# A change to a kernel

A Trainium2 kernel in Tile. Each change is traced through the code before it is run; then its result is given, and at the end why.

## The inputs

From the reference program:

~~~python
D_MODEL = 1024
BATCH = 1
SEQ = 256
DEPTH = 2
HEAD_DIM = 64
ROPE_THETA = 10000.0
A_Q_HEADS = 8
A_KV_HEADS = 2
A_WINDOW = 128
A_BLOCK = 128
B_Q_HEADS = 8
B_Q_RANK = 256
B_IDX_HEADS = 8
B_IDX_DIM = HEAD_DIM
B_TOPK_MAX = 256
B_QBLOCK = 128
C_HEADS = 16
C_BLOCK = 256
C_TOPK = 3
C_QCHUNK = 16
D_FF = 4 * D_MODEL
N_EVEN = (DEPTH + 1) // 2
N_ODD = DEPTH // 2
DN_ALPHA = (2 * DEPTH) ** 0.25
DN_BETA = (8 * DEPTH) ** -0.25
LN_EPS = 1e-5
RMS_EPS = 1e-6
AB_WIDTHS = (A_Q_HEADS * HEAD_DIM, A_KV_HEADS * HEAD_DIM, A_KV_HEADS * HEAD_DIM,
             B_Q_RANK, HEAD_DIM, HEAD_DIM, B_IDX_DIM, B_IDX_HEADS)
AB_IN_WIDTH = sum(AB_WIDTHS)
AB_MIX_WIDTH = (A_Q_HEADS + B_Q_HEADS) * HEAD_DIM
C_WIDTH = C_HEADS * HEAD_DIM
kernel_name = "hybrid_swa_dsa_moba_deepnorm_adaln"
_drawn_inputs = setup_inputs
def setup_inputs(seed: int = 0) -> dict:
    key = jax.random.key(seed)
    ks = jax.random.split(key, 20)
    f32 = jnp.float32
    n = lambda k, shp, s: jax.random.normal(k, shp, f32) * s
    D = D_MODEL
    return {
        "x": n(ks[0], (BATCH, SEQ, D), 1.0),
        "c": n(ks[1], (BATCH, D), 1.0),
        "positions": jnp.broadcast_to(jnp.arange(SEQ, dtype=jnp.int32)[None, :], (BATCH, SEQ)),
        "ab_w_in": n(ks[2], (N_EVEN, D, AB_IN_WIDTH), D ** -0.5),
        "ab_q_norm": 1.0 + n(ks[3], (N_EVEN, B_Q_RANK), 0.02),
        "ab_w_uq": n(ks[4], (N_EVEN, B_Q_RANK, B_Q_HEADS * HEAD_DIM), B_Q_RANK ** -0.5),
        "ab_w_uiq": n(ks[5], (N_EVEN, B_Q_RANK, B_IDX_HEADS * B_IDX_DIM), B_Q_RANK ** -0.5),
        "ab_sinks": n(ks[6], (N_EVEN, A_Q_HEADS), 1.0),
        "ab_w_out": n(ks[7], (N_EVEN, AB_MIX_WIDTH, D), AB_MIX_WIDTH ** -0.5 * DN_BETA),
        "c_w_in": n(ks[8], (N_ODD, D, 3 * C_WIDTH), D ** -0.5),
        "c_w_out": n(ks[9], (N_ODD, C_WIDTH, D), C_WIDTH ** -0.5 * DN_BETA),
        "ada_w": n(ks[10], (DEPTH, 2, D, 3 * D), 0.1 * D ** -0.5),
        "ada_b": n(ks[11], (DEPTH, 2, 3 * D), 0.02),
        "ln_g": 1.0 + n(ks[12], (DEPTH, 2, D), 0.02),
        "ln_b": n(ks[13], (DEPTH, 2, D), 0.02),
        "mlp_w1": n(ks[14], (DEPTH, D, D_FF), D ** -0.5),
        "mlp_w2": n(ks[15], (DEPTH, D_FF, D), D_FF ** -0.5 * DN_BETA),
    }
def setup_inputs(seed=0):
    import zlib
    import numpy as np
    out = dict(_drawn_inputs(seed))
    spreads = {}
    factors = {'ab_q_norm': 8.0, 'ab_sinks': 8.0}
    for name, (base, spread) in spreads.items():
        noise = np.random.default_rng([zlib.crc32(name.encode()), seed]).standard_normal(out[name].shape)
        drawn = base * np.exp(spread * noise) if base else spread * noise
        out[name] = __import__('jax').numpy.asarray(drawn.astype(out[name].dtype))
    for name, factor in factors.items():
        out[name] = (out[name] * factor).astype(out[name].dtype)
    return out
~~~

## The kernel

This version passes the check below. Parts that the changes do not touch are left out, as marked.

~~~python
import math
from contextlib import ExitStack, contextmanager
import numpy as np
import concourse.bass as bass
import concourse.mybir as mybir
import concourse.tile as tile
from concourse._compat import with_exitstack
from concourse.masks import make_identity
F32 = mybir.dt.float32
BF16 = mybir.dt.bfloat16
F32R = mybir.dt.float32r
I32 = mybir.dt.int32
AF = mybir.ActivationFunctionType
ALU = mybir.AluOpType
P = 128
D = 1024
KT = 8
NB = 2
HD = 64
ALPHA = 4 ** 0.25
LN_EPS = 1e-5
RMS_EPS = 1e-6
NEG = -1e30
SENT = -3e38
BIG = 3e38
NTOP = 64
IW_SCALE = 8 ** -0.5 * 64 ** -0.5
S_ADAB, S_LNG, S_LNB, S_QN, S_SINK, S_INV, S_C, S_END = 0, 96, 128, 160, 162, 170, 202, 210
NRAW = 4
NSPLIT = 6
SPLITS_LATER, ADA_LATER, ROWS_LATER = 200, 300, 0
LATER = {("ci", 0, 0): -1000, ("ci", 0, 1): -1000, ("co", 1, 1): -300, ("wo", 2, 0): 400, ("ada", 1, 5): 500, "cM1": 30, "cO011": -300, "cO100": 100, "wO010": 30, "wO110": -40, "wY10": -80}
X_STEPS = ({8: 4, 9: 4}, 13), ({i: 1 for i in range(3, 11)}, 12)
BESIDE = {"a0": [2, 2, 2, 2], "a1": [2, 2, 2, 2], "b0": [2, 2, 2, 2], "c10": [3, 1, 1, 1]}
def cw_parts(value, bits, count):
    parts, rest = [], value
    for _ in range(count):
        e = math.floor(math.log2(abs(rest)))
        q = 2.0 ** (e - bits + 1)
        c = math.floor(rest / q) * q
        parts.append(c)
        rest -= c
    return parts
@with_exitstack
def trunk(ctx: ExitStack, tc, c, x, pos, small, ln, ada, w_g, w_g1, w_uq, w_out, c_in, c_out, w1, w2, out):
    nc = tc.nc
    const = ctx.enter_context(tc.tile_pool(name="const", bufs=1))
    wp = ctx.enter_context(tc.tile_pool(name="wp", bufs=NRAW))
    sp = ctx.enter_context(tc.tile_pool(name="sp", bufs=NSPLIT))
    hp = ctx.enter_context(tc.tile_pool(name="hp", bufs=1))
    work = ctx.enter_context(tc.tile_pool(name="work", bufs=1))
    psum = ctx.enter_context(tc.tile_pool(name="psum", bufs=1, space=bass.MemoryType.PSUM))
    def pa(name):
        return psum.tile([P, 512], F32, name=name, tag="a", bufs=2)
    def pb(name):
        return psum.tile([P, 512], F32, name=name, tag="b", bufs=2)
    def pc(name):
        return psum.tile([P, 512], F32, name=name, tag="c", bufs=2)
    def pd(name):
        return psum.tile([P, 512], F32, name=name, tag="d", bufs=2)
    def col(shape, name, bufs=4, dtype=F32):
        return work.tile(shape, dtype, name=name, tag=name, bufs=bufs)
    def by_tensor(key):
        return key[0] == "ada" and (key[1], key[2] // 8) in ((0, 1), (1, 0))
    @contextmanager
    def later(n):
        if not n:
            yield
            return
        at = tc.cur_priority
        tc.cur_priority = at + n
        yield
        tc.cur_priority = at + (tc.cur_priority - at - n)
    def ada_ss(i):
        return [("ada", i, k) for k in range(8)]
    def ada_g(i):
        return [("ada", i, 8 + j) for j in range(4)]
    plan = [tuple(int(n) if n.isdigit() else n for n in key.split("_")) for key in (
        "g_0 g1_0 ada_0_2 ada_0_3 g_1 g1_1 ada_0_4 ada_0_5 g_2 g1_2 ada_0_6 ada_0_7 g_3 g1_3 "
        "uq ada_0_8 ada_0_9 ada_0_10 ada_0_11 wo_0 ada_1_0 ada_1_1 ada_1_2 wo_1 ada_1_3 ada_1_4 wo_2 "
        "ada_1_5 ada_1_6 wo_3 ada_1_7"
    ).split()]
    def mlp_plan(l, more, room):
        more, p = list(more), [("w1", l, 0)]
        for i in range(16):
            p += [("w1", l, j) for j in {13: (14, 15), 14: ()}.get(i, (i + 1,)) if j < 16] + [("w2", l, i)]
            take = room[i]
            p += more[:take]
            more = more[take:]
        assert not more
        return p
    plan += mlp_plan(0, ada_g(1) + ada_ss(2) + ada_g(2) + ada_ss(3)[:6], [0, 0] + 6 * [2] + 2 * [1] + 4 * [2] + [0, 0])
    plan += [("ci", j) for j in range(8)] + ada_ss(3)[6:7] + [("ci", 8), ("ci", 9)] + ada_ss(3)[7:] + [("ci", 10), ("ci", 11)]
    plan += [("co", j) for j in range(4)]
    plan += mlp_plan(1, ada_g(3), [0, 0] + 4 * [1] + 10 * [0])
    place = {key: i for i, key in enumerate(plan)}
    source = {"ada": lambda i, o: ada[i, o], "g": lambda k: w_g[k], "g1": lambda k: w_g1[k], "uq": lambda: w_uq,
              "wo": lambda j: w_out[j], "ci": lambda j: c_in[j], "co": lambda j: c_out[j],
              "w1": lambda l, i: w1[l, i], "w2": lambda l, i: w2[l, i]}
    raw, parts, state = {}, {}, {"next": 0, "taken": 0, "half": 0, "critical": None, "rows": None, "copied": None, "columns": None}
    def direct():
        return sum(key[0] in ("g", "g1") for key in plan[state["taken"]:state["next"] + 1])
    def fill():
        while state["next"] < len(plan) and state["next"] < state["taken"] + NRAW + direct():
            key = plan[state["next"]]
            src = source[key[0]](*key[1:])
            if key[0] in ("g", "g1"):
                cuts, tag = ((0, 712, 1424), "wl") if key[0] == "g" else ((0, 1024), "wh")
                parts[key] = []
                for lo, hi in zip(cuts, cuts[1:]):
                    t = sp.tile([P, 1024], F32, name="w_" + key[0], tag=tag)[:, :hi - lo]
                    nc.sync.dma_start(t, src[:, lo:hi])
                    parts[key].append(t)
                state["next"] += 1
                if key == ("g1", 0):
                    load_early(1)
                continue
            t = wp.tile([P, 2048], F32, name="w_" + "_".join(map(str, key)), tag="w")
            if key[:2] == ("ada", 0) and key[2] < 8:
                for j in range(2):
                    nc.sync.dma_start(t[:, j * D:(j + 1) * D], src[:, j * D:(j + 1) * D])
            else:
                nc.sync.dma_start(t[:, :src.shape[1]], src)
            raw[key] = t
            state["next"] += 1
    def split(dh, dl, src):
        nc.scalar.copy(dh, src)
        return nc.vector.tensor_sub(dl, src, dh.bitcast(F32))
    def take():
        key = plan[state["taken"]]
        w = raw.get(key)
        if w is None:
            pass
        elif key[0] == "uq":
            parts[key] = [w[:, :1024], w[:, 1024:]]
        elif by_tensor(key):
            with later(ROWS_LATER):
                ada_rows(key, w)
        elif key[0] == "ada":
            j = state["half"]
            with later(LATER.get(key, ADA_LATER)):
                state["half"] = ada_product(key, j, w[:, j * D:(j + 1) * D])
            if state["half"]:
                return
        else:
            cuts = (0, 1024, 2048)
            parts[key] = []
            for part, (lo, hi) in enumerate(zip(cuts, cuts[1:])):
                if key in (("w1", 0, 0), ("w1", 1, 0), ("w2", 0, 15)):
                    wh, wl = (work.tile([P, 1024], F32R, name=n, tag="q4", bufs=5) for n in ("wh", "wl"))
                elif key in (("wo", 0), ("co", 0)):
                    if lo == 0:
                        wide = [t.rearrange("p k q -> p (k q)") for t in new_hT()]
                    wh, wl = wide[0][:, lo:hi], wide[1][:, lo:hi]
                else:
                    wh = sp.tile([P, 1024], F32R, name="wh", tag="wh")[:, :hi - lo]
                    wl = sp.tile([P, 1024], F32R, name="wl", tag="wl")[:, :hi - lo]
                half = (*key, part)
                with later(LATER.get(half, SPLITS_LATER)):
                    split(wh, wl, w[:, lo:hi])
                parts[key].append((wh, wl))
        state["taken"] += 1
        fill()
    def beside(count=1):
        while count > 0 and state["taken"] < len(plan):
            key = plan[state["taken"]]
            if key[0] != "ada" and key not in [("wo", j) for j in range(4)]:
                break
            count -= (key[0] == "ada") * (1 + by_tensor(key))
            take()
    def need(key):
        while place[key] >= state["taken"]:
            take()
        if by_tensor(key):
            ada_columns()
            ada_end()
        return parts.get(key)
    def ahead(count):
        while count and state["taken"] < len(plan):
            if plan[state["taken"]][0] != "ada":
                count -= 1
            take()
    def mm3(ps, a, b, start, stop):
        nc.tensor.matmul(ps, a[0], b[0], start=start, stop=False)
        nc.tensor.matmul(ps, a[0], b[1], start=False, stop=False)
        nc.tensor.matmul(ps, a[1], b[0], start=False, stop=stop)
    crow = work.tile([1, 1040], F32, name="crow", tag="vv", bufs=2)[:, :D]
    nc.sync.dma_start(crow, c)
    sm = const.tile([P, S_END], F32, name="sm")
    nc.sync.dma_start(sm, small)
    posi = const.tile([P, NB], I32, name="posi")
    nc.sync.dma_start(posi, pos)
    early = {}
    def load_early(k):
        for j in range(2):
            early[k, j] = work.tile([P, D], F32, name="early", tag="q4", bufs=5)
            nc.sync.dma_start(early[k, j], ada[0, k, :, j * D:(j + 1) * D])
    xt = []
    for b in range(NB):
        t = const.tile([P, D], F32, name=f"x{b}")
# ... lines 201 to 204 left out
    ones = work.tile([1, 1040], F32, name="ones", tag="vv", bufs=2)[:, :P]
    nc.gpsimd.memset(ones, 1.0)
    cB = const.tile([P, D], F32, name="cB")
    for h in range(2):
        ps = pa("ps_c")
        nc.tensor.matmul(ps, ones, crow[:, h * 512:(h + 1) * 512], start=True, stop=True)
        nc.scalar.activation(cB[:, h * 512:(h + 1) * 512], ps, AF.Silu)
    cT = const.tile([P, KT], F32, name="cT")
    nc.scalar.activation(cT, sm[:, S_C:S_C + KT], AF.Silu)
    ident = const.tile([P, P], F32, name="ident")
    make_identity(nc, ident)
    four = const.tile([P, 1], F32, name="four")
    nc.vector.tensor_reduce(out=four, in_=ident[:, ::32], op=ALU.add, axis=mybir.AxisListType.X)
    identb = const.tile([P, P], BF16, name="identb")
    nc.gpsimd.tensor_copy(identb, ident)
    mA = const.tile([P, 256], F32, name="mA")
    mC = const.tile([P, 256], F32, name="mC")
# ... lines 222 to 229 left out
    sel = const.tile([24, KT, P], BF16, name="sel")
# ... lines 231 to 234 left out
    mhalf = const.tile([P, 1], F32, name="mhalf")
    nc.gpsimd.memset(mhalf, -0.5)
    def rsqrt(dst, src):
        state["pow"] = nc.gpsimd.tensor_tensor(out=dst, in0=src, in1=mhalf, op=ALU.pow)
    nsink = const.tile([P, 8], F32, name="nsink")
    nc.gpsimd.tensor_scalar(nsink, sm[:, S_SINK:S_SINK + 8], -1.0, None, op0=ALU.mult)
    mods = [const.tile([P, 24], F32, name=f"mod{i}") for i in range(4)]
    facA = [const.tile([P, KT], F32, name=f"facA{i}") for i in range(4)]
    facB = [const.tile([P, KT], F32, name=f"facB{i}") for i in range(4)]
    def ada_bias(key, j):
        _, i, o = key
        ch = o + 8 * j if o < 8 else 2 * o + j
        return mods[i][:, ch:ch + 1], sm[:, S_ADAB + 24 * i + ch:S_ADAB + 24 * i + ch + 1]
    def ada_product(key, j, w):
        junk = work.tile([P, D], BF16, name="junk", tag="junk", bufs=1)
        m, bias = ada_bias(key, j)
        state[key, j] = nc.vector.tensor_tensor_reduce(out=junk, in0=w, in1=cB, scale=1.0, scalar=bias,
                                                       op0=ALU.mult, op1=ALU.add, accum_out=m)
        if j == 1:
            ada_factors(key)
        return 1 - j
    def behind(what, m):
        if what in state:
            tc.add_manual_dep(m.ins, state[what].ins.name, mybir.DependencyInfo(
                mybir.DependencyClass.NoSync, mybir.DependencyReason.DATA))
    def in_turn(m):
        behind("turn", m)
        state["turn"] = m
    def ada_rows(key, w):
        ada_columns()
        ps = pa("ps_ada")
        for k in range(KT):
            g = slice(32 * (k % 4), 32 * (k % 4 + 1))
            in_turn(nc.tensor.matmul(ps[g, :256], cT[:, k:k + 1].to_broadcast([P, 32]),
                                     w[:, 256 * k:256 * (k + 1)], start=k < 4, stop=k >= 4))
        state["rows"] = key, ps
    def ada_copy():
        if state["rows"] is None:
            return
        (key, ps), state["rows"] = state["rows"], None
        rows = work.tile([P, 512], F32, name="adarows", tag="r2", bufs=8)[:, :256]
        behind("exp", nc.scalar.copy(rows, ps[:, :256]))
        state["copied"] = key, ps, rows
    def ada_columns():
        ada_end()
        ada_copy()
        if state["copied"] is None:
            return
        (key, ps, rows), state["copied"] = state["copied"], None
        for j in range(2):
            in_turn(nc.tensor.matmul(ps[:, 256 + j:257 + j], rows[:, j * P:(j + 1) * P], four, start=True, stop=True))
        state["columns"] = key, ps
    def ada_end():
        if state["columns"] is None:
            return
        (key, ps), state["columns"] = state["columns"], None
        _, i, o = key
        a, z, step = (o, o + 9, 8) if o < 8 else (2 * o, 2 * o + 2, 1)
        behind("least", nc.vector.tensor_add(mods[i][:, a:z:step], ps[:, 256:258],
                                             sm[:, S_ADAB + 24 * i + a:S_ADAB + 24 * i + z:step]))
        ada_factors(key)
    done = set()
    def ada_factors(key):
        _, i, o = key
        done.add((i, o))
        if o < 8 and (i == 0 or (i, o ^ 1) in done):
            a, z = (o, o + 1) if i == 0 else (o & 6, (o & 6) + 2)
            m = mods[i]
            if i == 0:
                nc.vector.tensor_scalar_add(facA[0][:, a:z], m[:, 8 + a:8 + z], 1.0)
            else:
                g = sm[:, S_LNG + 8 * (i - 1) + a:S_LNG + 8 * (i - 1) + z]
                bb = sm[:, S_LNB + 8 * (i - 1) + a:S_LNB + 8 * (i - 1) + z]
                nc.vector.scalar_tensor_tensor(facA[i][:, a:z], in0=m[:, 8 + a:8 + z], scalar=1.0, in1=g,
                                               op0=ALU.add, op1=ALU.mult)
                nc.vector.scalar_tensor_tensor(facB[i][:, a:z], in0=m[:, 8 + a:8 + z], scalar=1.0, in1=bb,
                                               op0=ALU.add, op1=ALU.mult)
                nc.vector.tensor_add(facB[i][:, a:z], facB[i][:, a:z], m[:, a:z])
    def row_bcast(cols, name):
# ... lines 314 to 320 left out
        ps = pc("ps_bt")
        nc.tensor.matmul(ps[:24, :P], pt.rearrange("p q k -> p (q k)"), identb, start=True, stop=True)
        rows = work.tile([24, P], BF16, name="bcrows", tag="bcrows", bufs=2)
        nc.scalar.copy(rows, ps[:24, :P])
        r = const.tile([P, D], F32, name=name, tag=name, bufs=1)
        for h in range(2):
            ps = pc("ps_bc")
            for j in range(4):
                nc.tensor.matmul(ps[:, j * P:(j + 1) * P], sel[:, 4 * h + j], rows, start=True, stop=True)
            nc.scalar.copy(r[:, h * 512:(h + 1) * 512], ps)
        return r
    def gate_row(i):
        need(("ada", i, 11))
        gc = col([P, KT], "gcol", 2)
        nc.vector.tensor_scalar_add(gc, mods[i][:, 16:24], 1.0)
        return row_bcast(gc, "gateB")
    def ln_rows(i):
        t = [const.tile([P, D], F32, name=n, tag=n, bufs=1) for n in ("lngB", "lnbB")]
        for j in range(2):
            nc.sync.dma_start(t[j], ln[j, i:i + 1].to_broadcast([P, D]))
        return t
    def new_hT():
        return [hp.tile([P, KT, 256], F32R, name=n, tag=n) for n in ("hTh", "hTl")]
    def modulate(src, b, i, hT):
        for h in range(2):
            ps = pc("ps_mod")
            for j in range(4):
                k = 4 * h + j
                nc.tensor.transpose(ps[:, j * P:(j + 1) * P], src[:, k * P:(k + 1) * P], ident)
            t = work.tile([P, 4, P], F32, name="h32", tag="r2", bufs=8)
            for j in range(4):
                k = 4 * h + j
                if h == 0 or b == 0:
                    nc.scalar.activation(t[:, j], ps[:, j * P:(j + 1) * P], AF.Identity,
                                         bias=facB[i][:, k:k + 1], scale=facA[i][:, k:k + 1])
                else:
                    nc.vector.tensor_scalar(t[:, j], ps[:, j * P:(j + 1) * P], facA[i][:, k:k + 1],
                                            facB[i][:, k:k + 1], op0=ALU.mult, op1=ALU.add)
            split(hT[0][:, 4 * h:4 * h + 4, b * P:(b + 1) * P], hT[1][:, 4 * h:4 * h + 4, b * P:(b + 1) * P], t)
    def project(ps, hT, b, pieces, n=512):
        per = KT // 4
        for k in range(KT):
            wh, wl = need(pieces[k // 4])[k // per % 2]
            s = slice((k % per) * n, (k % per + 1) * n)
            q = slice(b * P, (b + 1) * P)
            mm3(ps[:, :n], (hT[0][:, k, q], hT[1][:, k, q]), (wh[:, s], wl[:, s]), k == 0, k == KT - 1)
    def rope(src, heads, b, dsts, eng=nc.vector):
        t1 = work.tile([P, 8, HD], F32, name="rope1", tag="r2", bufs=8)[:, :heads]
        t2 = work.tile([P, 8, HD], F32, name="rope2", tag="r2", bufs=8)[:, :heads]
        cs = cosT[:, b:b + 1, :].to_broadcast([P, heads, HD])
        lo = sinT[:, b:b + 1, :32].to_broadcast([P, heads, 32])
        hi = sinT[:, b:b + 1, 32:].to_broadcast([P, heads, 32])
        eng.tensor_mul(t1, src, cs)
        eng.tensor_mul(t2[:, :, :32], src[:, :, 32:], lo)
        eng.tensor_mul(t2[:, :, 32:], src[:, :, :32], hi)
        for d, view in dsts:
            state["vector"] = eng.tensor_add(d, view(t1), view(t2))
    plain = lambda t: t
    def evac(ps, n=512):
        t = work.tile([P, 512], F32, name="evac", tag="r2", bufs=8)
        nc.scalar.copy(t[:, :n], ps[:, :n])
        return t
    def heads_of(t):
        return t.rearrange("p (h d) -> p h d", d=HD)
    def to_T(srcs, dst):
        ps = pc("ps_T")
        for j, s in enumerate(srcs):
            nc.tensor.transpose(ps[:, j * P:(j + 1) * P], s, ident)
        for d, rows in dst:
            nc.scalar.copy(d[rows], ps[rows, :len(srcs) * P].rearrange("p (n q) -> p n q", q=P))
    def attend(b, qT, kT, vv, mask, y, apart, sinks, side=""):
        nk = P * (b + 1)
        negm = col([P, 8], "negm")
        room = iter(BESIDE.get(side, [3] * 4 if apart else [0] * 4))
        head = lambda p, half: half * 4 + p if apart else 2 * p + half
        heads = "p (h q) -> p h q" if apart else "p (q h) -> p h q"
        for p0 in (0, 2):
            pv = pd("ps_pv")
# ... lines 399 to 405 left out
    def advance():
        for s in pipe[::-1]:
            if next(s, pipe) is pipe:
                pipe.remove(s)
    def drain():
        while pipe:
            advance()
    def half_step(b, p0, half, qT, kT, vv, mask, y, heads, head, sinks, negm, pv):
        nk = P * (b + 1)
        ps = pb("ps_s")
        pr = work.tile([P, 2, 256], F32, name="prob", tag="prob", bufs=3)
# ... lines 417 to 419 left out
        for j in range(2):
            hd = head(p0 + j, half)
            state["least"] = nc.vector.tensor_tensor_reduce(
                out=pr[:, j, :nk], in0=ps[:, j * 256:j * 256 + nk], in1=mask, scale=-(HD ** -0.5),
                scalar=(nsink[:, hd:hd + 1] if sinks else BIG), op0=ALU.add, op1=ALU.min,
                accum_out=negm[:, hd:hd + 1])
            state["exp"] = nc.scalar.activation(pr[:, j, :nk], pr[:, j, :nk], AF.Exp, bias=negm[:, hd:hd + 1], scale=-1.0)
# ... lines 427 to 432 left out
        flat = work.tile([P, 512], F32, name="probT", tag="probT", bufs=2)[:, :2 * nk]
        nc.scalar.copy(flat, pt[:, :2 * nk])
        yield
        for j in range(2):
# ... lines 437 to 446 left out
        if sinks:
# ... lines 448 to 451 left out
            nc.vector.reciprocal(den, den)
        else:
            nc.vector.reciprocal(den, pv[:, :, :, 64:65])
        yv = y.rearrange(heads.replace("q)", "q d)").replace("h)", "h d)") + " d", h=2, d=HD)[:, :, p0:p0 + 2, :]
        nc.vector.tensor_mul(yv, pv[:, :, :, :64], den.to_broadcast([P, 2, 2, HD]))
    def together(*gens):
        gens = list(gens)
        while gens:
            for g in list(gens):
                if next(g, gens) is gens:
                    gens.remove(g)
    def y_half(y, yT, h):
        ps = pc("ps_yT")
        for j in range(4):
            nc.tensor.transpose(ps[:, j * P:(j + 1) * P], y[:, (4 * h + j) * P:(4 * h + j + 1) * P], ident)
        t = evac(ps)
        split(yT[0][:, 4 * h:4 * h + 4], yT[1][:, 4 * h:4 * h + 4], t.rearrange("p (n q) -> p n q", q=P))
    def new_yT(b):
        hi = work.tile([P, KT, P], F32R, name="yTh", tag="q4", bufs=5)
        if b == 0:
            return hi, work.tile([P, KT, P], F32R, name="yTl", tag="q4", bufs=5)
        lo = work.tile([P, 1040], F32R, name="yTl", tag="vv", bufs=2)[:, :D]
        return hi, lo.rearrange("p (n q) -> p n q", n=KT)
    def out_part(ps, yT, key, kq, start, stop):
        halves = need(key)
        for k in range(4):
            wh, wl = halves[k // 2]
            s = slice((k % 2) * 512, (k % 2 + 1) * 512)
            kt = 4 * kq + k
            mm3(ps, (yT[0][:, kt], yT[1][:, kt]), (wh[:, s], wl[:, s]), start and k == 0, stop and k == 3)
    def new_z():
        return work.tile([P, D], F32, name="z", tag="w4", bufs=2), col([P, 2, 6], "stats")
    def residual(b, h, ps, gB, zst):
        z, st = zst
        s = slice(h * 512, (h + 1) * 512)
        nc.vector.tensor_mul(z[:, s], ps, gB[:, s])
        nc.vector.scalar_tensor_tensor(z[:, s], in0=xt[b][:, s], scalar=ALPHA, in1=z[:, s], op0=ALU.mult, op1=ALU.add)
        nc.vector.bn_stats(st[:, h], z[:, s])
    def moments(st):
        mv = col([P, 2], "mv")
        nc.vector.bn_aggr(mv, st.rearrange("p a s -> p (a s)"))
        rs = col([P, 1], "rs")
        nc.vector.tensor_scalar_add(rs, mv[:, 1:2], LN_EPS)
        rsqrt(rs, rs)
        return mv, rs
    def norm(b, zst):
        z, st = zst
        mv, rs = moments(st)
        for h in range(2):
            s = slice(h * 512, (h + 1) * 512)
            nc.vector.tensor_scalar(z[:, s], z[:, s], mv[:, 0:1], rs, op0=ALU.subtract, op1=ALU.mult)
    def new_x(zs, gb):
        for b in range(NB):
            for h in range(2):
                s = slice(h * 512, (h + 1) * 512)
                behind("vector", nc.vector.tensor_mul(xt[b][:, s], zs[b][0][:, s], gb[0][:, s]))
                yield
                behind("vector", nc.vector.tensor_add(xt[b][:, s], xt[b][:, s], gb[1][:, s]))
                yield
    def renew(finish, gb, i):
        need(("ada", i, 7))
        ahead(1)
        zs = [new_z() for b in range(NB)]
        hT = new_hT()
        for b in range(NB):
            finish(b, zs[b])
            norm(b, zs[b])
            modulate(zs[b][0], b, i, hT)
            if b == 0:
                ahead(1)
        return hT, new_x(zs, gb)
    xT = [work.tile([P, 4, 256], F32, name=f"xT{h}", tag="w4", bufs=2) for h in range(2)]
    for h in range(2):
        for b in range(NB):
            to_T([xt[b][:, (4 * h + j) * P:(4 * h + j + 1) * P] for j in range(4)], [(xT[h][:, :, b * P:(b + 1) * P], slice(0, P))])
    g0, g2 = ([f(n) for b in range(NB)] for f, n in ((pb, "ps_g0"), (pd, "ps_g2")))
    g1 = [pa("ps_g1") for b in range(NB)]
    def group(ps, b, k, hk, s):
        w = need(("g", k // 2))[k % 2]
        nc.tensor.matmul(ps[b][:, :s.stop - s.start], hk[:, b * P:(b + 1) * P], w[:, s], start=k == 0, stop=k == KT - 1)
    for k in range(KT):
        if k < 2:
            for j in range(2):
                ada_product(("ada", 0, k), j, early[k, j])
        else:
            need(("ada", 0, k))
        if k == 0:
            h32 = hp.tile([P, KT, 256], F32, name="h32", tag="hTh")
        hk = h32[:, k]
        shift, scale = mods[0][:, k:k + 1], facA[0][:, k:k + 1]
        nc.scalar.activation(hk, xT[k // 4][:, k % 4], AF.Identity, bias=shift, scale=scale)
        need(("g", k // 2))
        need(("g1", k // 2))
        for b in range(NB):
            group(g0, b, k, hk, slice(0, 456))
# ... lines 547 to 551 left out
    posf = const.tile([P, NB], F32, name="posf")
    m = nc.vector.tensor_copy(posf, posi)
    tc.add_manual_dep(m.ins, state[("ada", 0, 1), 1].ins.name, mybir.DependencyInfo(
        mybir.DependencyClass.NoSync, mybir.DependencyReason.DATA))
    ang = const.tile([P, NB, 32], F32, name="ang")
    for b in range(NB):
        nc.vector.tensor_scalar_mul(ang[:, b], sm[:, S_INV:S_INV + 32], posf[:, b:b + 1])
    kk = const.tile([P, NB, 32], F32, name="kk")
    magic = 1.5 * 2 ** 23
    nc.vector.tensor_scalar(kk, ang, 1.0 / (2 * math.pi), magic, op0=ALU.mult, op1=ALU.add)
    nc.vector.tensor_scalar_add(kk, kk, -magic)
    for part in cw_parts(2 * math.pi, 6, 7):
        nc.vector.scalar_tensor_tensor(ang, in0=kk, scalar=-part, in1=ang, op0=ALU.mult, op1=ALU.add)
    lim = float(np.nextafter(np.float32(math.pi), np.float32(0)))
    nc.vector.tensor_scalar(ang, ang, lim, -lim, op0=ALU.min, op1=ALU.max)
    cosT = const.tile([P, NB, HD], F32, name="cosT")
    sinT = const.tile([P, NB, HD], F32, name="sinT")
    nc.scalar.activation(sinT[:, :, 32:], ang, AF.Sin)
    nc.scalar.activation(sinT[:, :, :32], ang, AF.Sin, scale=-1.0)
    nc.vector.tensor_scalar(kk, ang, -1.0, None, op0=ALU.mult)
    nc.vector.tensor_max(kk, kk, ang)
    nc.vector.tensor_scalar(kk, kk, -1.0, math.pi / 2, op0=ALU.mult, op1=ALU.add)
    nc.scalar.activation(cosT[:, :, :32], kk, AF.Sin)
    nc.scalar.activation(cosT[:, :, 32:], kk, AF.Sin)
    warm = const.tile([P, 1], F32, name="warm")
    nc.scalar.activation(warm, cosT[:, 0, :1], AF.Exp)
    acc, g0 = g0, work.tile([P, 1040], F32, name="g0", tag="vv", bufs=2)
    g0 = [g0[:, :512], g0[:, 512:1024]]
    for b in range(NB):
        state["critical"] = nc.scalar.copy(g0[b][:, :456], acc[b][:, :456])
    need(("uq",))
    aq, ak = [evac(g1[b]) for b in range(NB)], [evac(g2[b], 256) for b in range(NB)]
    pair = work.tile([P, 4, 256], F32, name="pair", tag="pair")
    mB, cqT = pair[:, :2], pair[:, 2:]
    keys = work.tile([P, 6, 256], F32, name="keys", tag="keys")
    akT, bkT, ikT = ([keys[:, 2 * i + half] for half in range(2)] for i in range(3))
    for kT in (akT, bkT, ikT):
        for half in range(2):
            nc.gpsimd.memset(kT[half][(1 - half) * HD:(2 - half) * HD], 0.0)
    iw = work.tile([P, NB, 8], F32, name="iw")
    vB = work.tile([P, NB, 65], F32, name="vB")
    vA = work.tile([P, NB, 2, 65], F32, name="vA")
    nc.gpsimd.memset(vB[:, :, 64:], 1.0)
    nc.gpsimd.memset(vA[:, :, :, 64:], 1.0)
    for b in range(NB):
        t = g0[b]
        sq = work.tile([P, D], BF16, name="junk", tag="junk", bufs=1)
# ... lines 599 to 603 left out
        cqn = work.tile([P, 256], F32, name="cqn", tag="prob2", bufs=2)
        nc.vector.tensor_scalar_mul(cqn, t[:, :256], ss)
        ps = pc("ps_cq")
# ... lines 607 to 611 left out
    for b in range(NB):
        t = g0[b]
        q = slice(b * P, (b + 1) * P)
        kd = work.tile([P, 4, 2, HD], F32, name="kd", tag="r2", bufs=8)[:, :2]
        rope(t[:, 256:512].rearrange("p (a t d) -> p a t d", a=2, t=2)[:, :, 0, :], 2, b,
             [(kd[:, :, 0], plain), (kd[:, :, 1], plain)])
        ps = pc("ps_kd")
        for j in range(2):
            nc.tensor.transpose(ps[:, j * P:(j + 1) * P], kd[:, j].rearrange("p a d -> p (a d)"), ident)
        for half in range(2):
            rows = slice(half * HD, (half + 1) * HD)
            nc.scalar.copy(ikT[half][rows, q], ps[rows, P:2 * P])
        for half in range(2):
# ... lines 625 to 628 left out
    def q4(name):
        return work.tile([P, 4, 256], F32, name=name, tag="q4", bufs=5)
    def to_qT(qf, dst, b):
        n = P // len(dst)
        to_T([qf[:, j * P:(j + 1) * P] for j in range(4)],
             [(d[:, :, b * P:(b + 1) * P], slice(i * n, (i + 1) * n)) for i, d in enumerate(dst)])
    iqT, aqT = q4("iqT"), q4("aqT")
    bqT = work.tile([P, 1040], F32, name="bqT", tag="vv", bufs=2)[:, :1024].rearrange("p (n q) -> p n q", n=4)
    hf = lambda t: t.rearrange("p (h q) d -> p h q d", h=2)
    def b_queries(which, b):
        ps = pa("ps_uq")
        q = slice(b * P, (b + 1) * P)
        for k in range(2):
            w = need(("uq",))[k]
            nc.tensor.matmul(ps, cqT[:, k, q], w[:, which * 512:which * 512 + 512], start=k == 0, stop=k == 1)
        return ps
    def b_rope(ps, dst, b):
        qr = work.tile([P, 8, HD], F32, name="qr", tag="r2", bufs=8)
        rope(heads_of(ps), 8, b, [(qr, plain)])
        to_qT(qr.rearrange("p h d -> p (h d)"), dst, b)
    def a_rope(ps, b):
        qr = work.tile([P, 4, 2, HD], F32, name="qr", tag="r2", bufs=8)
        rope(heads_of(ps), 8, b, [(qr.rearrange("p q h d -> p h q d"), hf)])
        to_qT(qr.rearrange("p q h d -> p (q h d)"), [aqT], b)
    def a_krope(t, b):
        kr = work.tile([P, 8, HD], F32, name="kr", tag="r2", bufs=8)
        rope(heads_of(t[:, :P]), 2, b, [(kr[:, :2], plain)])
        nc.vector.tensor_copy(vA[:, b, :, :64], heads_of(t[:, P:256]))
        ps = pc("ps_T")
        nc.tensor.transpose(ps[:, :P], kr[:, :2].rearrange("p h d -> p (h d)"), ident)
        for half in range(2):
            rows = slice(half * HD, (half + 1) * HD)
            nc.scalar.copy(akT[half][rows, b * P:(b + 1) * P], ps[rows, :P])
    def index(b):
        nk = P * (b + 1)
        m = mC[:, P:] if b == 0 else mC
        sc = work.tile([P, 256], F32, name="score", tag="prob2", bufs=2)
        first = True
        for p0 in (0, 2):
            for half in range(2):
                ps = pb("ps_i")
                rl = work.tile([P, 2, 256], F32, name="rl", tag="prob", bufs=3)
# ... lines 671 to 680 left out
    def select(b, sc):
        nk = P * (b + 1)
        m = mC[:, P:] if b == 0 else mC
        for r in range(NTOP // 8):
            mx = col([P, 8], "mx")
            nc.vector.max(out=mx, in_=sc[:, :nk])
            nc.vector.match_replace(out=sc[:, :nk], in_to_replace=mx, in_values=sc[:, :nk], imm_value=SENT)
            if r % 2 and r < NTOP // 8 - 1:
                yield
        nc.vector.tensor_scalar(sc[:, :nk], sc[:, :nk], -2e38, NEG, op0=ALU.is_gt, op1=ALU.mult)
        nc.vector.tensor_add(mB[:, b, :nk], sc[:, :nk], m)
    ys = [work.tile([P, D], F32, name=f"y{b}", tag="w4", bufs=2) for b in range(NB)]
    def a_prep(b):
        a_krope(ak[b], b)
        a_rope(aq[b], b)
    def a_side(b):
        yield from attend(b, aqT, lambda p, half: akT[half], lambda kb, hd: vA[:, kb, hd // 4], mA[:, P:] if b == 0 else mA,
                          ys[b][:, :512], True, True, "a%d" % b)
    def b_side(b):
        yield from attend(b, bqT, lambda p, half: bkT[half], lambda kb, hd: vB[:, kb], mB[:, b, :P * (b + 1)], ys[b][:, 512:],
                          False, False, "b%d" % b)
    scores = [None, None]
    def index_keys(b):
        scores[b] = index(b)
    def steps(*todo):
        for f, *args in todo:
            with later(LATER.get(names[f] + str(args[0]), 0)):
                f(*args)
            yield
    def iq(b):
        b_rope(b_queries(1, b), [iqT], b)
    def bq(b):
        b_rope(b_queries(0, b), [bqT], b)
# ... lines 714 to 720 left out
    def pick(b):
        if b not in picks:
            picks[b] = select(b, scores[b])
        next(picks[b], None)
    todo = {"i": index_keys, "q": bq, "s": pick, "a": a_prep, "k": iq}
    names = {f: n for n, f in todo.items()}
    st = ["a0", "i0 a1 i1 s0", "a1", "s0 s0 s0 s1", "b0", "b1"]
    side = lambda n: (a_side if n[0] == "a" else b_side)(int(n[1]))
    ops = lambda t: steps(*[(todo[n[0]], int(n[1])) for n in t.split()])
    together(side(st[0]), ops(st[1]))
    together(side(st[2]), ops(st[3]))
    def mixed_out(ys, name, i, first, second, under_first, under_second, after):
        yT, accs, zs, got = [None, None], {}, {}, {}
        got["ln"] = ln_rows(i)
        def step(s):
            op, *n = s
            b = int(n[0]) if n else 0
            if op in todo:
                with later(LATER.get(s, 0)):
                    todo[op](b)
            if op == "Y":
                if n[1] == "0":
                    yT[b] = new_yT(b)
                with later(LATER.get(name[0] + s, 0)):
                    y_half(ys[b], yT[b], int(n[1]))
                if n[1] == "1":
                    zs[b] = new_z()
            elif op == "O":
                h, kq = int(n[1]), int(n[2])
                if (b, h) not in accs:
                    accs[b, h] = pa("ps_out")
                need((name, 2 * h + kq))
                with later(LATER.get(name[0] + s, 0)):
                    out_part(accs[b, h], yT[b], (name, 2 * h + kq), kq, kq == 0, kq == 1)
            elif op == "G":
                with later(LATER.get(name[0] + s, 0)):
                    got["gate"] = gate_row(i)
            elif op == "R":
                with later(LATER.get(name[0] + s, 0)):
                    residual(b, int(n[1]), accs[b, int(n[1])], got["gate"], zs[b])
            elif op == "N":
                with later(LATER.get(name[0] + s, 0)):
                    norm(b, zs[b])
            elif op == "M":
                if b == 0:
                    need(("ada", i + 1, 7))
                    got["h"] = new_hT()
                with later(LATER.get(name[0] + s, -100)):
                    modulate(zs[b][0], b, i + 1, got["h"])
        def go(todo):
            for group in todo.split("|"):
                for s in group.split():
                    step(s)
                yield
# ... lines 775 to 778 left out
        def rest():
            step("M1")
            return new_x([zs[0], zs[1]], got["ln"])
        return got["h"], rest
    hT, rest = mixed_out(ys, "wo", 0, side(st[4]), side(st[5]),
                         "s1 Y00 | s1 | s1 | | O000 Y10 | | | O100",
                         " | G | Y01 O001 | O010 O011 | R01 | R00",
                         "Y11 O101 | O110 R10 | | O111 N0 | R11 | M0 | N1")
    def mlp(l, hT, rest, rows):
        held = l == 0
        steps, at = X_STEPS[l]
        acc = [[(pd if b else pa)("ps_m2") for h in range(2)] for b in range(NB)]
        us = {}
        def first(i):
            halves = need(("w1", l, i))
            ps = pb("ps_m1")
            for f in range(2):
                for k in range(KT):
                    wh, wl = halves[k // 4]
                    s = slice((k % 4) * 256 + f * P, (k % 4) * 256 + (f + 1) * P)
                    mm3(ps[:, f * 256:(f + 1) * 256], (wh[:, s], wl[:, s]), (hT[0][:, k], hT[1][:, k]), k == 0, k == KT - 1)
            r = work.tile([P, 512], F32, name="relu", tag="r2", bufs=8)
            uh = work.tile([P, 512], F32R, name="uh", tag="r2", bufs=8)
            ul = work.tile([P, 512], F32R, name="ul", tag="r2", bufs=8)
            nc.scalar.activation(r, ps, AF.Relu)
            nc.scalar.activation(r, r, AF.Square)
            state["vector"] = split(uh, ul, r)
            us[i] = uh, ul
        def first_tokens(i, b):
            halves = need(("w1", l, i))
            q = slice(b * P, (b + 1) * P)
            ps = pb("ps_m1")[:, :256]
            for k in range(KT):
                wh, wl = halves[k // 4]
                s = slice((k % 4) * 256, (k % 4 + 1) * 256)
                mm3(ps, (hT[0][:, k, q], hT[1][:, k, q]), (wh[:, s], wl[:, s]), k == 0, k == KT - 1)
            r = work.tile([P, 512], F32, name="relu", tag="r2", bufs=8)
            if b == 0:
                us[i] = [work.tile([P, 512], F32R, name=n, tag="r2", bufs=8) for n in ("uh", "ul")]
            nc.scalar.activation(r[:, :256], ps, AF.Relu)
            pt = pc("ps_u")
            for f in range(2):
                nc.tensor.transpose(pt[:, f * P:(f + 1) * P], r[:, f * P:(f + 1) * P], ident)
            nc.scalar.activation(r[:, 256:], pt[:, :256], AF.Square)
            split(*(u.rearrange("p (f t) -> p f t", f=2)[:, :, q] for u in us[i]),
                  r[:, 256:].rearrange("p (f t) -> p f t", f=2))
        def second(i, b, h):
            halves = need(("w2", l, i))
            for f in range(2):
                s = slice(f * 256 + b * P, f * 256 + (b + 1) * P)
                wh, wl = halves[f]
                o = slice(h * 512, (h + 1) * 512)
                mm3(acc[b][h], (us[i][0][:, s], us[i][1][:, s]), (wh[:, o], wl[:, o]),
                    i == 0 and f == 0, i == 15 and f == 1)
        need(("w1", l, 1))
        for i in range(2):
            first_tokens(i, 0)
        more = rest()
        for i in range(2):
            first_tokens(i, 1)
        for i in range(16):
            if i >= 1:
                need(("w2", l, i - 1))
            if i > 1:
                first(i)
            if i == at:
                gB, gb = rows()
            for _ in range(steps.get(i, 0)):
                next(more)
            if i < 15:
                need(("w1", l, i + 1))
            if 1 <= i < 15:
                for b in range(NB):
                    for h in range(2):
                        if not (held and b and i == 14):
                            second(i - 1, b, h)
        need(("w2", l, 15))
        def finish(b, zst):
            if held and b:
                for h in range(2):
                    second(13, b, h)
            for h in range(2):
                for i in (14, 15):
                    second(i, b, h)
                residual(b, h, acc[b][h], gB, zst)
        return finish, gb
    finish, gb = mlp(0, hT, rest, lambda: (gate_row(1), ln_rows(1)))
    hT, more = renew(finish, gb, 2)
    ys = [work.tile([P, D], F32, name=f"y{b}", tag="w4", bufs=2) for b in range(NB)]
    def c_project(g, got):
        qT = q4("cqT_")
        kT = [q4("ckT_"), work.tile([P, 4 + 2 * g, 256], F32, name="ckT_", tag=("pair", "keys")[g])[:, :4]]
        for half in range(2):
            nc.gpsimd.memset(kT[half][(1 - half) * HD:(2 - half) * HD], 0.0)
        vv = work.tile([P, 1040], F32, name="vv", tag="vv", bufs=2)
        vv = vv.rearrange("p (b h e) -> p b h e", b=NB, h=8)
        got += [qT, kT, vv]
        nc.gpsimd.memset(vv[:, :, :, 64:], 1.0)
        def products(part, b):
            ps = pa("ps_c")
            project(ps, hT, b, [("ci", 6 * g + 2 * part), ("ci", 6 * g + 2 * part + 1)])
            if part == 2:
                nc.scalar.copy(vv[:, b, :, :64], heads_of(ps))
            else:
                b_rope(ps, ([qT], kT)[part], b)
        for part, b in ([(0, 0), (1, 0), (0, 1), (1, 1)] if g == 0 else [(0, 0), (0, 1), (1, 0), (1, 1)]) + [(2, 0), (2, 1)]:
            products(part, b)
            if b == 1:
                ahead(1)
            if g == 0 and (part, b) != (0, 0):
                for _ in range(2):
                    next(more, None)
            yield
    def c_attend(g, got, blocks=range(NB)):
        qT, kT, vv = got
        for b in blocks:
            yield from attend(b, qT, lambda p, half: kT[half][:, p], lambda kb, hd: vv[:, kb, hd], mC[:, P:] if b == 0 else mC,
                              ys[b][:, g * 512:(g + 1) * 512], False, False, "c%d%d" % (g, b))
    got = [[], []]
    together(c_project(0, got[0]))
    together(c_attend(0, got[0]), c_project(1, got[1]))
    hT, rest = mixed_out(ys, "co", 2, c_attend(1, got[1], [0]), c_attend(1, got[1], [1]),
                         "| | Y00 | | O000 | | Y10",
                         "G | O100 | Y01 O001 R00 | O010 | O011 R01 | N0",
                         "Y11 O101 O110 R10 O111 R11 N1 M0")
    finish, gb = mlp(1, hT, rest, lambda: (gate_row(3), ln_rows(3)))
    zs = [new_z() for b in range(NB)]
    halves = [slice(0, 512), slice(512, D)]
    def beside_vector(b, s, mv, rs, after=None):
        nb = col([P, 1], "nb")
        z = zs[b][0]
        nc.vector.scalar_tensor_tensor(nb, in0=mv[:, 0:1], scalar=-1.0, in1=rs, op0=ALU.mult, op1=ALU.mult)
        nc.scalar.activation(z[:, s], z[:, s], AF.Identity, bias=nb, scale=rs)
        m = nc.gpsimd.tensor_mul(xt[b][:, s], z[:, s], gb[0][:, s])
        if after:
            tc.add_manual_dep(m.ins, after.ins.name, mybir.DependencyInfo(
                mybir.DependencyClass.NoSync, mybir.DependencyReason.DATA))
        nc.gpsimd.tensor_add(xt[b][:, s], xt[b][:, s], gb[1][:, s])
        (nc.scalar if after else nc.sync).dma_start(out[b * P:(b + 1) * P, s], xt[b][:, s])
    finish(0, zs[0])
    first = moments(zs[0][1])
    beside_vector(0, slice(0, 672), *first)
    finish(1, zs[1])
    mv, rs = moments(zs[1][1])
    beside_vector(0, slice(672, D), *first, after=state["pow"])
    for s in halves:
        z = zs[1][0]
        nc.vector.scalar_tensor_tensor(z[:, s], in0=z[:, s], scalar=mv[:, 0:1], in1=gb[0][:, s],
                                       op0=ALU.subtract, op1=ALU.mult)
        nc.vector.scalar_tensor_tensor(xt[1][:, s], in0=z[:, s], scalar=rs, in1=gb[1][:, s], op0=ALU.mult, op1=ALU.add)
        nc.sync.dma_start(out[P:, s], xt[1][:, s])
def _ktiles(w, cols):
    k = w.shape[0] // P
    return w[:, cols].reshape(k, P, -1).transpose(1, 0, 2).reshape(P, -1)
def _layout(a):
# ... lines 934 to 936 left out
    arrs["pos"] = a["positions"][0].reshape(NB, P).T
    lane = lambda v: v.reshape(-1, P).T
    small = [lane(a["ada_b"].reshape(-1)), lane(a["ln_g"].reshape(-1)), lane(a["ln_b"].reshape(-1)),
             lane(a["ab_q_norm"][0]), np.broadcast_to(a["ab_sinks"], (P, 8)),
             np.broadcast_to((10000.0 ** (-np.arange(0, HD, 2, dtype=np.float32) / np.float32(HD))).astype(np.float32)[None], (P, 32)),
             lane(a["c"].reshape(-1))]
    arrs["ln"] = np.stack([a["ln_g"].reshape(4, D), a["ln_b"].reshape(4, D)])
# ... lines 944 to 949 left out
        arrs["ada"][i, o] = _ktiles(m, slice(None))
# ... lines 951 to 959 left out
    arrs["w1"] = np.stack([np.stack([_ktiles(m, slice(256 * i, 256 * i + 256)) for i in range(16)]) for m in a["mlp_w1"]])
    arrs["w2"] = a["mlp_w2"].reshape(2, 16, 2, P, D).transpose(0, 1, 3, 2, 4).reshape(2, 16, P, 2 * D)
    return {k: np.ascontiguousarray(v) for k, v in arrs.items()}
def kernel(**inputs):
    import concourse.bacc as bacc
    from concourse.bass_utils import run_bass_kernel_spmd as run
    arrs = _layout({k: np.asarray(v) for k, v in inputs.items()})
    nc = bacc.Bacc("TRN2", target_bir_lowering=False, num_devices=1)
    args = {k: nc.dram_tensor(f"in_{k}_dram", v.shape, mybir.dt.from_np(v.dtype), kind="ExternalInput").ap()
            for k, v in arrs.items()}
    o = nc.dram_tensor("out_0_dram", (NB * P, D), F32, kind="ExternalOutput").ap()
    with tile.TileContext(nc) as tc:
        trunk(tc, out=o, **args)
    r = run(nc, [{f"in_{k}_dram": v for k, v in arrs.items()}], core_ids=[0])
    return r.results[0]["out_0_dram"].reshape(1, NB * P, D)
~~~

## The check

Each version is built for the chip and then run in the instruction-level simulator with its race detector on. The run must end, and the outputs must be finite and agree with the reference within bounds. A version can fail by a data race, a semaphore race, a deadlock, NaN or inf, wrong values, a read of memory that it has not written, or a refusal by the build. The simulator fills memory that was never written with NaN and refuses most reads of bytes that still belong to an earlier tile. Tile gives a tile its slot at its first write; tiles of one tag take their slots in the order in which the code first writes them, while other ready work may be reordered; a deadlock over slots is found when the kernel is built. The race detector takes semaphore waits and drains, with what follows from them, as order. Queue order serves between TensorE's matmuls and transposes, except in the row-tile case below; on another engine it does not order a compute instruction's write after an earlier compute instruction's read, whatever the distance. It also counts as data races, when nothing orders them, two engines on one PSUM bank and 32-partition quadrant, reads included; two matmuls from different row tiles of one tiling mode into one bank and quadrant; and two Pool instructions in which different Q7 cores both read or both write the same 16 partitions, the cores being counted from each operand's start partition. A wait on an engine's compute instruction covers its earlier compute instructions. Most reads of SBUF or PSUM bytes last written under another tensor's name are refused, padding included.

## Change 1, to the kernel above

~~~diff
--- before.py
+++ after.py
@@ -29,7 +29,7 @@
 NRAW = 4
 NSPLIT = 6
 SPLITS_LATER, ADA_LATER, ROWS_LATER = 200, 300, 0
-LATER = {("ci", 0, 0): -1000, ("ci", 0, 1): -1000, ("co", 1, 1): -300, ("wo", 2, 0): 400, ("ada", 1, 5): 500, "cM1": 30, "cO011": -300, "cO100": 100, "wO010": 30, "wO110": -40, "wY10": -80}
+LATER = {("co", 1, 1): -300, ("wo", 2, 0): 400, ("ada", 1, 5): 500, "cM1": 30, "cO011": -300, "cO100": 100, "wO010": 30, "wO110": -40, "wY10": -80}
 X_STEPS = ({8: 4, 9: 4}, 13), ({i: 1 for i in range(3, 11)}, 12)
 BESIDE = {"a0": [2, 2, 2, 2], "a1": [2, 2, 2, 2], "b0": [2, 2, 2, 2], "c10": [3, 1, 1, 1]}
 def cw_parts(value, bits, count):
@@ -124,7 +124,7 @@
             raw[key] = t
             state["next"] += 1
     def split(dh, dl, src):
-        nc.scalar.copy(dh, src)
+        state["cast"] = nc.scalar.copy(dh, src)
         return nc.vector.tensor_sub(dl, src, dh.bitcast(F32))
     def take():
         key = plan[state["taken"]]
@@ -146,7 +146,7 @@
             cuts = (0, 1024, 2048)
             parts[key] = []
             for part, (lo, hi) in enumerate(zip(cuts, cuts[1:])):
-                if key in (("w1", 0, 0), ("w1", 1, 0), ("w2", 0, 15)):
+                if key in (("w1", 0, 0), ("w1", 1, 0), ("w2", 0, 15), ("ci", 0)):
                     wh, wl = (work.tile([P, 1024], F32R, name=n, tag="q4", bufs=5) for n in ("wh", "wl"))
                 elif key in (("wo", 0), ("co", 0)):
                     if lo == 0:
@@ -157,7 +157,9 @@
                     wl = sp.tile([P, 1024], F32R, name="wl", tag="wl")[:, :hi - lo]
                 half = (*key, part)
                 with later(LATER.get(half, SPLITS_LATER)):
-                    split(wh, wl, w[:, lo:hi])
+                    m = split(wh, wl, w[:, lo:hi])
+                if key == ("ci", 1):
+                    behind("normed", m)
                 parts[key].append((wh, wl))
         state["taken"] += 1
         fill()
@@ -484,9 +486,10 @@
     def residual(b, h, ps, gB, zst):
         z, st = zst
         s = slice(h * 512, (h + 1) * 512)
-        nc.vector.tensor_mul(z[:, s], ps, gB[:, s])
+        m = nc.vector.tensor_mul(z[:, s], ps, gB[:, s])
         nc.vector.scalar_tensor_tensor(z[:, s], in0=xt[b][:, s], scalar=ALPHA, in1=z[:, s], op0=ALU.mult, op1=ALU.add)
         nc.vector.bn_stats(st[:, h], z[:, s])
+        return m
     def moments(st):
         mv = col([P, 2], "mv")
         nc.vector.bn_aggr(mv, st.rearrange("p a s -> p (a s)"))
@@ -499,7 +502,7 @@
         mv, rs = moments(st)
         for h in range(2):
             s = slice(h * 512, (h + 1) * 512)
-            nc.vector.tensor_scalar(z[:, s], z[:, s], mv[:, 0:1], rs, op0=ALU.subtract, op1=ALU.mult)
+            state["normed"] = nc.vector.tensor_scalar(z[:, s], z[:, s], mv[:, 0:1], rs, op0=ALU.subtract, op1=ALU.mult)
     def new_x(zs, gb):
         for b in range(NB):
             for h in range(2):
@@ -510,7 +513,6 @@
                 yield
     def renew(finish, gb, i):
         need(("ada", i, 7))
-        ahead(1)
         zs = [new_z() for b in range(NB)]
         hT = new_hT()
         for b in range(NB):
@@ -800,7 +802,9 @@
             r = work.tile([P, 512], F32, name="relu", tag="r2", bufs=8)
             uh = work.tile([P, 512], F32R, name="uh", tag="r2", bufs=8)
             ul = work.tile([P, 512], F32R, name="ul", tag="r2", bufs=8)
-            nc.scalar.activation(r, ps, AF.Relu)
+            m = nc.scalar.activation(r, ps, AF.Relu)
+            if held and i == 15:
+                behind("cast", m)
             nc.scalar.activation(r, r, AF.Square)
             state["vector"] = split(uh, ul, r)
             us[i] = uh, ul
@@ -839,6 +843,9 @@
         for i in range(16):
             if i >= 1:
                 need(("w2", l, i - 1))
+            if held and i == 15:
+                need(("w2", l, i))
+                ahead(1)
             if i > 1:
                 first(i)
             if i == at:
@@ -860,7 +867,9 @@
             for h in range(2):
                 for i in (14, 15):
                     second(i, b, h)
-                residual(b, h, acc[b][h], gB, zst)
+                m = residual(b, h, acc[b][h], gB, zst)
+                if held and b:
+                    behind("normed", m)
         return finish, gb
     finish, gb = mlp(0, hT, rest, lambda: (gate_row(1), ln_rows(1)))
     hT, more = renew(finish, gb, 2)
~~~

### Trace

1. The diff, hunk by hunk.
 - `LATER` loses `("ci", 0, 0)` and `("ci", 0, 1)`. Both splits of `ci 0` go from offset -1000 to `SPLITS_LATER` = 200.
 - `split` records its ScalarE copy in `state["cast"]`.
 - `take`: `("ci", 0)` now takes its four [128,1024] F32R halves from tag `q4` (bufs=5) instead of `sp` tags `wh`/`wl` (6 each). The VectorE subtraction of `("ci", 1)` is put behind `state["normed"]`.
 - `residual` returns its first multiply. `norm` records its `tensor_scalar` in `state["normed"]`.
 - `renew` loses its first `ahead(1)`.
 - `first`: in layer 0 at i == 15, the Relu is put behind `state["cast"]`.
 - The `mlp` loop: in layer 0 at i == 15, `need(("w2", l, i))` and `ahead(1)` run before `first(i)`.
 - `finish`: in layer 0 with b == 1, the residual multiply is put behind `state["normed"]`.

2. Priorities. An offset moves instructions among ready work and changes no data dependency. The removed -1000 entries take no wait away. This closes at `tc.cur_priority = at + n`.

3. What does the moved `ahead(1)` take? In `mlp_plan(0, ...)`, i = 13 appends `w1 14`, `w1 15`, then `w2 13`. For i = 14 the `w1` list is `()`, so only `w2 14` follows, with its 0 of `more` (`room[14]`). For i = 15, `(16,)` fails `j < 16`, so only `w2 15` follows, and `room[15]` is 0. The room list has 2+6+2+4+2 = 16 entries. Next in the plan is `[("ci", j) for j in range(8)]`. At loop trip 15, `need(("w2", 0, 14))` leaves `taken` at `w2 15`. The new `need` takes that, leaving `taken` at `ci 0`. `ahead(1)` finds a key that is not `ada`, reduces the count to 0 and takes exactly `("ci", 0)`. In the code, its splits are therefore issued before `first(15)`.

4. Trips that could have run past this point. At i = 2, `w2 1` and `w1 2` are taken, with the `w1 3` need after. At i = 13, `rows()` calls `gate_row(1)`, which needs `("ada", 1, 11)`. That is in the first four of `more`, so it was taken long before. At i = 14, `need(("w1", 0, 15))` is already covered by `w2 13` having been taken. None of these reaches `ci 0`.

5. Slots of tag `q4`, which has five. `w2 15` writes, in this order: wh part 0, wl part 0, wh part 1, wl part 1. Call them A, B, C, D. The earlier users are over or independent of this MLP's tail: `early`, `iqT`/`aqT`, the `yTh`/`yTl` tiles and the halves of `("w1", 0, 0)`, whose readers are the two `first_tokens(0, ·)` calls. At best all five slots are free for A, leaving one slot after D. `ci 0` then writes wh part 0 (E), wl part 0 (F), wh part 1 (G), wl part 1 (H). E takes the fifth slot. F is the sixth live tile, and G the seventh. Both need one of A to D, or E, to be released.

6. Could E be released early? Its readers are the `project` products in `c_project(0, ...)`, for `pieces[0]` = `("ci", 0)`. These read `hT` from `renew`, which comes from `modulate` after `finish`. E therefore stays alive past the end of the MLP, and the slots for F and G must come from A to D.

7. When are A to D released? Their readers are the `mm3` calls of `second(15, b, h)`, with `wh, wl = halves[f]`. At f = 0 they read A and B, at f = 1 C and D. Every call also reads `us[15][0]` and `us[15][1]`. Those are `uh`, `ul`, written in `first(15)` by `split(uh, ul, r)`, where `r` is written by `m = nc.scalar.activation(r, ps, AF.Relu)` and then squared. No tile among A to D can be released before that Relu has run.

8. What does `state["cast"]` hold at that Relu? Each `split` overwrites it. The last calls before it are the two parts of `ci 0` taken in `ahead(1)`. Inside `first(15)`, `need(("w1", 0, 15))` takes nothing, and the `split(uh, ul, r)` of the same trip comes after the Relu. `first(14)` is older. The value is therefore `nc.scalar.copy(dh, src)` for `ci 0` part 1, the first write of G. Had it held the copy of part 0, the fifth slot would have satisfied it. It does not, since the loop in `take` runs over both cuts.

9. Direction of the edge. `behind(what, m)` passes `m.ins` and the name of the earlier recorded instruction. The same call puts `posf` behind an `ada` product and the row copy behind `exp`, always the new instruction after the recorded one. Here it places Relu(15) after the copy into G. The dependency class is NoSync, which adds no semaphore, but both instructions are on ScalarE and the scheduler must keep that order.

10. Following the chain: the copy into G needs a slot. A slot needs at least one of A to D released. The release needs `second(15, ·, ·)`, which needs `uh`, `ul`, then `r`, then Relu(15). Relu(15) must follow the copy into G. The cycle closes. Reordering within the tag does not help: first writes occur in code order, so G also waits for F, which already finds no slot. Priority offset 200 cannot break a dependency. If the queue were emitted with a wait for the slot instead, the in-order ScalarE queue would hold the copy ahead of the Relu, and the run would stop there.

11. Is there any other way out? A slot beyond five would help, but every `q4` use passes `bufs=5`. A tile shared between `ci 0` parts would help too, but each part calls `work.tile` twice. A guard that skips the edge would be `if what in state`. The key is present after the first split, and `held` is true for l = 0. The edge is therefore always added.

12. The remaining hunks. `state["normed"]` at the take of `ci 1` in `renew` is the h = 1 `tensor_scalar` of `norm(0)`, already issued with no need of `ci 1`. At `finish(1)` the residual multiply is behind that same instruction, earlier in VectorE work. These edges point backwards and hold no scarce slot that `norm(0)` needs. The layer-1 `finish` has `held` false. The new `ci 0` operands keep the F32R dtype and width of the other halves, so no operand rule changes. Left-out `attend`, `index` and `mixed_out` lines do not touch trip 15.

13. Forecast. The `normed` edges and the priority change look harmless. The `cast` edge, together with `ci 0` in the five-slot tag, closes a slot cycle on every schedule. It is expected to be reported while the kernel is built, as a deadlock over slots.

Verdict before the run: it deadlocks (chance of passing: 3 in 100).

### Result

The version deadlocked.

~~~text
DeadlockException: Deadlock detected!
Tile wl_3190 (needed by I-3192, InstTensorTensor from kernel.py::128) is waiting for a slot of tag 'q4' of pool 'work' (bufs=5); all of that tag's slots are held by wh_3179, wh_3183, wh_3189, wl_3180, wl_3184.
Tile w_ci_4_3197 (needed by I-3198, InstDMACopy from kernel.py::123) is waiting for a slot of tag 'w' of pool 'wp' (bufs=4); all of that tag's slots are held by w_ci_0_3158, w_ci_1_3167, w_ci_2_3177, w_ci_3_3187.
Tile lngB_4097 (needed by I-4099, InstDMACopy from kernel.py::342) is waiting for a slot of tag 'lngB' (without tag= or offset=, a tile's tag is its name) of pool 'const' (bufs=1); all of that tag's slots are held by lngB_3013.
Tile lnbB_4098 (needed by I-4100, InstDMACopy from kernel.py::342) is waiting for a slot of tag 'lnbB' (without tag= or offset=, a tile's tag is its name) of pool 'const' (bufs=1); all of that tag's slots are held by lnbB_3014.
If the tiles on a line above must be live at the same time, raise bufs= for their tag or give some of them another tag.
  line 980, in kernel: with tile.TileContext(nc) as tc:
~~~

## Trying a fix

Steps 5 to 10 found it. The five holders wh_3179, wl_3180, wh_3183, wl_3184 and wh_3189 are their A to E; wl_3190, needed by subtraction I-3192, is F. The repair must give `("ci", 0)` four `q4` slots independent of Relu(15), so `("w2", 0, 15)` goes to `sp`.

~~~diff
--- before.py
+++ after.py
@@ -147,5 +147,5 @@
             parts[key] = []
             for part, (lo, hi) in enumerate(zip(cuts, cuts[1:])):
-                if key in (("w1", 0, 0), ("w1", 1, 0), ("w2", 0, 15), ("ci", 0)):
+                if key in (("w1", 0, 0), ("w1", 1, 0), ("ci", 0)):
                     wh, wl = (work.tile([P, 1024], F32R, name=n, tag="q4", bufs=5) for n in ("wh", "wl"))
                 elif key in (("wo", 0), ("co", 0)):
~~~

The four `ci 0` halves fit in five `q4` slots before Relu(15). In `sp`, `w2 15` follows `w1 15`, `w2 13` and `w2 14`; its slots come from `w1 15`, released by the matmuls of `first(15)`, which precede the Relu. The main risk is later: `ckT_` takes the fifth `q4` slot, so `cqT_` waits for the (0, 1) projection, which needs only the rope of (0, 0) to free its PSUM tile. No cycle appears there. Chance of passing: 86 in 100.

The patched version passed the check.

The run confirms that the shortage in `q4` was the fault and that the `cqT_` wait closes no cycle. It cures the fault: the early take, the Relu edge and the `normed` edges stay. It gives up the `q4` halves of layer 0's `w2 15`, whose splits in `sp` now wait for tiles of `w1 15`. It tested no hunk alone, and the patched version was not run on a chip. The try's "must give `("ci", 0)` four `q4` slots" is stricter than the cycle asks: only three of its tiles, E to G, need a slot before Relu(15), since the fourth is first written by a subtraction that the Relu does not wait for.

## Why change 1 failed

The deciding rule comes from the stated check and the code: a tag's tiles are first written in code order, so the recorded cast waits for every earlier `q4` tile, and a NoSync edge binds the schedule even though it adds no semaphore. Before the change `ci 0` did not use `q4`, and no edge held the Relu back, so the `w2 15` tiles could always be released.

On a chip. The build stops while the instructions are being ordered, so no program exists and nothing reaches a chip.

The trace in hindsight. The forecast was right, by the real cause; steps 8 to 10 decided it, with the slot count of step 5.

Two side claims are false. Step 4: "At i = 2, `w2 1` and `w1 2` are taken"; `w1 2` was taken at i = 1 by `need(("w1", l, i + 1))`, so `w2 1` and then `w1 3` are taken. Step 11: "A slot beyond five would help"; the recorded cast needs the seventh tile, so one more slot is not enough and two are needed.

Step 5's view that earlier `q4` users were finished rested partly on left-out `attend` and `index` lines; the list of holders settles it. Step 12's view that the `normed` edges are harmless fits the passing run, since the patched version keeps them, but they were not run on their own.

To carry over. When an ordering edge puts an instruction behind the first write of a tile in a shared tag, count the tag's live tiles up to that write, and check that no slot it needs is released only by work ordered after it.
